# A change to a kernel

A Trainium2 kernel in raw Bass. Each change is traced through the code before it is run; then its result is given, and at the end why.

## The inputs

From the reference program:

~~~python
D_MODEL = 1024
BATCH = 1
SEQ = 512
DEPTH = 2
N_META = 16
N_EVEN = (DEPTH + 1) // 2
N_ODD = DEPTH // 2
LRU_WIDTH = D_MODEL // 2
LRU_HEADS = 4
LRU_HEAD_DIM = LRU_WIDTH // LRU_HEADS
CONV_WIDTH = 4
LRU_C = 8.0
MLA_HEADS = 8
MLA_NOPE = 64
MLA_ROPE = 32
MLA_V = 64
MLA_Q_RANK = D_MODEL // 4
MLA_KV_RANK = D_MODEL // 8
ATTN_BLOCK = 128
EVEN_IN = 2 * LRU_WIDTH + MLA_Q_RANK + MLA_KV_RANK + MLA_ROPE
EVEN_MIX = LRU_WIDTH + MLA_HEADS * MLA_V
RET_HEADS = 4
RET_QK_DIM = D_MODEL // RET_HEADS
RET_V_DIM = 2 * RET_QK_DIM
RET_CHUNK = 128
RET_IN = 2 * RET_HEADS * RET_QK_DIM + 2 * RET_HEADS * RET_V_DIM
RET_MIX = RET_HEADS * RET_V_DIM
D_FF = 4 * D_MODEL
ROPE_BASE = 10000.0
DN_ALPHA = (2 * DEPTH) ** 0.25
DN_BETA = (8 * DEPTH) ** -0.25
EPS = 1e-5
NEG_INF = -1e30
N_MIXERS = 2
N_CONV_LAYERS = (DEPTH + N_MIXERS - 1) // N_MIXERS
N_ATTN_LAYERS = DEPTH // N_MIXERS
CONV_WIDTH_2 = 3
N_HEADS = 16
KV_LATENT = 128
N_IDX_HEADS = 8
IDX_DIM = 64
TOPK_MAX = 256
def setup_inputs(seed=0):
    out = dict(first_inputs(seed))
    for name, value in second_inputs(seed + 1).items():
        if name != "x":
            out[name + "_2"] = value
    return out
def setup_inputs(seed=0):
    import zlib
    import numpy as np
    out = dict(_drawn_inputs(seed))
    spreads = {}
    factors = {'ev_b_rg_a': 8.0,
     'ev_b_rg_x': 8.0,
     'ev_q_norm_g': 8.0,
     'ev_kv_norm_g': 8.0,
     'kv_norm_g_2': 8.0,
     'kidx_ln_g_2': 8.0,
     'kidx_ln_b_2': 8.0,
     'router_bg_2': 8.0,
     'router_be_2': 7.974}
    for name, (base, spread) in spreads.items():
        noise = np.random.default_rng([zlib.crc32(name.encode()), seed]).standard_normal(out[name].shape)
        drawn = base * np.exp(spread * noise) if base else spread * noise
        out[name] = __import__('jax').numpy.asarray(drawn.astype(out[name].dtype))
    for name, factor in factors.items():
        out[name] = (out[name] * factor).astype(out[name].dtype)
    return out
~~~

## The kernel

This version passes the check below. Parts that the changes do not touch are left out, as marked.

~~~python
import math
from contextlib import ExitStack
import numpy as np
import concourse.bass as bass
from concourse import mybir
F = mybir.dt.float32
FR = mybir.dt.float32r
U = mybir.dt.uint32
I = mybir.dt.int32
ALU = mybir.AluOpType
ACT = mybir.ActivationFunctionType
AX = mybir.AxisListType.X
T1 = 528
T2 = 512
# ... lines 15 to 20 left out
ARC = 17664
TT = [(0, 128), (128, 128), (256, 128), (384, 128), (512, 16)]
CAP = 64
# ... lines 24 to 29 stand in the diff
         ("ev_kv_norm_g", 1), ("conv_k_2", 24)]
GROWS = ["ln1_g_2", "ln1_b_2", "ln2_g_2", "ln2_b_2"]
class Queue:
# ... lines 33 to 43 left out
    def quiet(self, fn, waits=()):
        self.ops.append((fn, list(waits), None, 0))
    def now(self):
        return (self.sem, self.n)
def program(nc, A, out, stop=None, dbg=None, parts=(1, 2)):
    ctx = ExitStack()
    with ctx:
# ... lines 51 to 54 left out
        PE, AC, DV, PO, SP = (Queue(sem(n)) for n in ("pe", "act", "dve", "pool", "sp"))
        compute = (PE, AC, DV, PO)
# ... lines 57 to 68 left out
        tmpA = sb("tmpA", [128, 6, T1])
# ... lines 70 to 75 left out
        class Arena:
            def __init__(self):
                self.at = 0
            def take(self, *dims, parts=128):
                n = 1
                for d in dims:
                    n *= d
                v = AR[0:parts, self.at:self.at + n]
                self.at += n
                assert self.at <= ARC, self.at
                if len(dims) == 2:
                    v = v.rearrange("p (a b) -> p a b", a=dims[0])
                if len(dims) == 3:
                    v = v.rearrange("p (a b c) -> p a b c", a=dims[0], b=dims[1])
                return v
# ... lines 91 to 98 left out
        def mm(o, l, r, start, stop, w=(), sig=False):
            f = lambda e: e.matmul(o, l, r, start=start, stop=stop, skip_group_check=True)
            if sig:
                return PE.q(f, w)
            PE.quiet(f, w)
        def tp(o, i, w=(), sig=False):
            k = i.shape[0]
            f = lambda e: e.transpose(o, i, ident[0:k, 0:k])
            if sig:
                return PE.q(f, w)
            PE.quiet(f, w)
# ... lines 110 to 113 left out
        def cp(E, o, i, *w):
            if E is AC:
                return E.q(lambda e: e.copy(o, i), w)
            return E.q(lambda e: e.tensor_copy(o, i), w)
# ... lines 118 to 125 left out
        def recip(o, i, *w):
            return DV.q(lambda e: e.reciprocal(o, i), w)
# ... lines 128 to 133 left out
        def barrier():
            marks = [E.now() for E in compute]
            for E in compute:
                E.quiet(None, marks)
            return marks
        class Landing:
            def __init__(self, name):
                self.sem = sem(name)
                self.n = 0
                self.free = []
            def load(self, E, o, i, *w):
                self.n += 16
                E.q(lambda e: e.dma_start(o, i), list(w) + self.free, sem=self.sem, by=16)
                return (self.sem, self.n)
        slots = [Landing(f"slot{i}") for i in range(NSLOT)]
        turn = [0]
        def load(srcs):
            i = turn[0] % NSLOT
            turn[0] += 1
            s = slots[i]
            o = srcs[0][1].shape[1]
            wide = sum(x[1].shape[2] for x in srcs)
            v = ring[:, i, 0:o * wide].rearrange("p (o n) -> p o n", o=o)
            at = 0
            for c, (q, src) in enumerate(srcs):
                n = src.shape[2]
                tok = s.load(SP, v[:, :, at:at + n], src)
                at += n
            s.free = []
            return v, tok, s
        def chunk(W, r0, nr, c0, nc_):
            return (None, W[r0:r0 + nr, c0:c0 + nc_].rearrange("(o p) n -> p o n", p=128))
# ... lines 166 to 184 left out
        unit = Turns(units)
# ... lines 186 to 212 left out
        def fetch(n):
            while len(got) < n:
                W, r0, kn, c0, width = plan[made[0] + len(got)]
                got.append(load([chunk(W, r0, kn * 128, c0, width)]))
        def pump():
            while len(ahead) < NWS - 1 and made[0] < len(plan):
                W, r0, kn, c0, width = plan[made[0]]
# ... lines 220 to 238 left out
        def dense(W, K, cols, rhs, evac, T, r0=0, unit=unit):
            def take(kg, j):
                hi, lo, wt_, p, what = ahead.pop(0)
                assert what[1:] == (r0 + 128 * kg, c0 + j), (what, r0, kg, c0, j)
                return hi, lo, wt_, p
            def step(k, kn, kg, part, uu, m):
                u, uw = uu
                hi, lo, wt_, p = part
                xh, xl, xw_ = rhs(kg + k)
                for n, (a_, b_) in enumerate(((hi, xh), (hi, xl), (lo, xh))):
                    for o, a, b in split(u, T, 0, m):
                        t = mm(o, a_[:, k, :], b_[:, a:b], kg + k == 0 and n == 0, kg + k == K - 1 and n == 2,
                               xw_ + wt_ + (uw if kg == 0 else []), sig=(k == kn - 1 and n == 2 and b == T))
                p.free = [t]
                return t
            for c0, width in cols:
                tiles = [(j, min(128, width - j)) for j in range(0, width, 128)]
                us = [unit() for _ in tiles]
                for kg in range(0, K, 8):
                    kn = min(8, K - kg)
                    done = []
                    if kg == 0 and c0 == cols[0][0] and len(tiles) == 2:
                        pump()
                        ps_ = [take(kg, j) for j, _ in tiles]
                        for k in range(kn):
                            done = [step(k, kn, kg, p, uu, m) for p, uu, (j, m) in zip(ps_, us, tiles)]
                    for i, (uu, (j, m)) in enumerate(zip(us, tiles)):
                        pump()
                        if done:
                            t = done[i]
                        else:
                            part = take(kg, j)
                            for k in range(kn):
                                t = step(k, kn, kg, part, uu, m)
                        if kg + kn == K:
                            pump()
                            uu[0].free = evac((c0 + j) // 128, uu[0], t)
        def dense_tok(W, K, cols, lhs, evac, *w):
            w = list(w)
            for c0, width in cols:
                us = [unit() for _ in range(2)]
                for kg in range(0, K, 8):
                    kn = min(8, K - kg)
                    if callable(W):
                        v, tok, s = load(W())
                    else:
                        v, tok, s = load([chunk(W, kg * 128, kn * 128, c0, width)])
                    for t in range(4):
                        u, uw = us[t // 2]
                        o = u.ap[:, 512 * (t % 2):512 * (t % 2) + width]
                        for k in range(kn):
                            q = mm(o, lhs(kg + k)[:, 128 * t:128 * t + 128], v[:, k, :],
                                   kg + k == 0, kg + k == K - 1, w + [tok] + (uw if kg == 0 else []),
                                   sig=(k == kn - 1))
                            w = []
                        if kg + kn == K:
                            u.free = u.free + evac(c0, t, o, q)
                    s.free = [q]
# ... lines 297 to 303 left out
        for name, n in VROWS:
            a = A[name]
            a = a if len(a.shape) == 2 else a[0]
            if name == "ev_conv_w" or name == "conv_k_2":
                src = a.rearrange("w (r c) -> (w r) c", c=128)
            else:
                src = a.rearrange("l (r c) -> (l r) c", c=128)
# ... lines 311 to 318 left out
        for E in compute:
# ... lines 320 to 330 left out
        def dump(name, ap):
            if dbg is not None and name in dbg:
                marks = [E.now() for E in compute]
                land = Landing("dbg_" + name)
                t = land.load(SP, dbg[name], ap, *marks)
                SP.quiet(None, [t])
                for E in compute:
                    E.quiet(None, [t])
        so_ = Landing("out")
        s_misc = Landing("misc")
        S, Q, SQ0, SQ1, MU, RS = (tmpA[:, i, :] for i in range(6))
# ... lines 342 to 366 left out
        def ln_apply(state, gname, bname, l):
            ub, wb = unit()
            for c, (x, y, w) in enumerate(((S, hT[:, 7, :], state["c"]), (Q, SQ1, state["d"]))):
                for i in range(5):
                    a, o = min(128 * i, 400), ub.ap[:, 5 * c + i:5 * c + i + 1]
                    mm(o, x[:, a:a + 128], onesn[:, 0:1], True, False, wb + [w[0]])
                    tb = mm(o, y[:, a:a + 128], onesn[:, 0:1], False, True, [w[1]], sig=(c == 1 and i == 4))
# ... lines 374 to 413 left out
        def xpose_in(dst_fn, src_fn, nf, wait):
            for f in range(nf):
                u, w = unit()
                for i, (t0, tn) in enumerate(TT):
                    t = tp(u.ap[:, t0:t0 + tn], src_fn(f, i), w + wait, sig=(i == 4))
# ... lines 419 to 443 left out
        if 1 in parts:
# ... lines 445 to 462 left out
            marks = [PE.now()]
# ... lines 464 to 477 left out
            W = A["ev_w_in"][0]
# ... lines 479 to 578 left out
            dense(W, 8, CX[:4], h_rhs, ev0, T1, unit=main)
            v, tok, s = load([chunk(W, 0, 1024, 1408, 32)])
            u, w = side()
            for k in range(8):
                for o, a, b in split(u, T1, 64, 96):
                    t = mm(o, v[:, k, :], hT[:, k, a:b], k == 0, k == 7, [tok] + w, sig=(k == 7))
# ... lines 585 to 587 left out
            vu, tu, su = load([chunk(A["ev_w_uq"][0], 0, 256, 0, 768)])
            vk, tkk, sk = load([chunk(A["ev_w_ukv"][0], 0, 128, 0, 1024)])
            vk = vk[:, 0, :]
            dense(W, 8, CX[4:], h_rhs, ev0, T1, unit=main)
            marks = [E.now() for E in compute]
            for E in (AC, DV, PO):
                E.quiet(None, marks)
            PE.quiet(None, [lru["q"], lru["kv"]])
            for c in range(4):
                hk[c] = parts_of(HS[:, 0, c, :], HS[:, 1, c, :], XC[:, c, :])
            AC.quiet(None, hk[3])
            DV.quiet(None, hk[3])
            PO.quiet(None, hk[3])
            dump("kpe", kpe[64:96, :])
            ar.at = 0
            KT = ar.take(8, T1)
            ar.at = base0
            QH = ar.take(8, T1)
# ... lines 606 to 608 left out
            OT = tmpA[:, 0:5, 0:512]
            tkt, tqh = {}, {}
            tr = None
            rots = (tmpA[0:96, 5, :], P0[0:96, 0, :])
            rotf = [[], []]
            for h in range(8):
                qh = QH[:, h, :]
                u, w = unit()
                for k in range(2):
                    for o, a, b in split(u, T1, 0, 96):
                        t = mm(o, vu[:, k, 96 * h:96 * h + 96], pQ[:, k, a:b], k == 0, k == 1, w + [tu], sig=(k == 1))
                q = cp(AC, halves(qh[0:96, :]), whole(u, T1, 0, 96), t)
                u.free = [q]
                u, w = unit()
                for o, a, b in split(u, T1, 0, 64):
                    t = mm(o, vk[:, 128 * h:128 * h + 64], pKV[:, a:b], True, True, w + [tkk], sig=True)
# ... lines 625 to 627 left out
                u, w = unit()
                for o, a, b in split(u, T1, 0, 96):
                    t = mm(o, rmat[0:96, 0:96], qh[0:96, a:b], True, True, w + [q], sig=True)
# ... lines 631 to 633 left out
                a2 = tt(PO, qh[0:96, :], qh[0:96, :], C96[0:96, :], ALU.mult, t)
                tqh[h] = tt(DV, qh[0:96, :], qh[0:96, :], rot, ALU.add, a1, a2)
                rotf[h % 2] = [tqh[h]]
            for i, (t0, tn) in enumerate(TT):
                u, w = unit()
                t = mm(u.ap[0:tn, 0:512], pKV[:, t0:t0 + tn],
# ... lines 640 to 651 left out
            kb = Turns([Unit(0), Unit(1)])
            tb_ = Turns([Bank(4), Bank(5)])
            ob = Turns([Bank(6), Bank(7)])
            PE.quiet(None, first)
            def scores(x):
                h, i = x // 5, x % 5
                t0, tn = TT[i]
                n_ = t0 + tn
                u, w = kb()
                for lo, hi in ((0, min(n_, 512)), (512, n_)):
                    if hi > lo:
                        q = mm(u.ap[0:tn, lo:hi], QH[0:96, h, t0:t0 + tn], KT[0:96, h, lo:hi], True, True,
                               w + tkt[h] + [tqh[h]], sig=True)
                held["s", x] = (u, q)
            def soft(x):
                i = x % 5
                t0, tn = TT[i]
                n_ = t0 + tn
                u, q = held["s", x]
                negm, den, inv = (sm[0:tn, c + x % 10:c + x % 10 + 1] for c in (20, 30, 40))
                dg = u.ap[0:tn, t0:n_]
                a = tt(DV, dg, dg, tri[0:tn, 0:tn], ALU.add, q)
                a = rmax(negm, u.ap[0:tn, 0:n_], a)
                a = ts(DV, negm, negm, -SC, None, ALU.mult, None, a)
                p = P0[0:tn, x % 3, 0:n_]
# ... lines 677 to 683 stand in the diff
                n = tn * (i + 1)
                u, w = tb_()
                for j in range(i + 1):
# ... lines 687 to 697 left out
            def weigh(x):
# ... lines 699 to 703 left out
                for j in range(i + 1):
                    jn = TT[j][1]
                    q = mm(u.ap[0:tn, 64 * i:64 * i + 64], PT[0:jn, x % 2, j * tn:j * tn + tn],
# ... lines 707 to 716 left out
            def turn_out(f):
                u, w = kb()
                for i, (t0, tn) in enumerate(TT):
                    t = tp(u.ap[:, t0:t0 + tn], OT[0:tn, i, 128 * f:128 * f + 128], w + [held["z", 2 * f + 1]],
# ... lines 721 to 733 stand in the diff
                    turn_out(x // 10 - 1)
            pump()
            turn_out(3)
            units[0].free, units[1].free = (v.free for v in kb.items)
            units[2].free = [x for v in tb_.items for x in v.free]
            units[3].free = [x for v in ob.items for x in v.free]
            dump("yev", HSf)
            st = ln_state()
            dense(A["ev_w_out"][0], 8, C4, h_rhs, ln_evac(st), T1)
            ln_apply(st, "ln_mix_g", "ln_mix_b", 0)
            dump("h1", hT[:, :, :])
            def mlp(l):
# ... lines 746 to 759 left out
                for hf in range(2):
                    dense(A["mlp_w1"][l], 8, [(2048 * hf + 256 * i, 256) for i in range(8)], h_rhs, up, T1)
                    dense(A["mlp_w2"][l], 16, C4, lambda k: (BR[:, 0, k, :], BR[:, 1, k, :], bk[k]),
# ... lines 763 to 765 left out
            dump("h2", hT[:, :, :])
# ... lines 767 to 772 left out
            vT = tmpA[:, 0:4, :]
            ta0, ta1 = tmpA[:, 4, :], tmpA[:, 5, :]
# ... lines 775 to 778 left out
            s_m2 = Landing("misc2")
            tcr = s_m2.load(PO, cR, A["c_ropeR"][0], *[E.now() for E in compute])
            tcr = s_m2.load(PO, sR, A["c_ropeR"][1])
            W = A["od_w_in"][0]
            s_d = Landing("decay")
            for h in range(4):
                qt = {}
                tD = s_d.load(PO, Dt, A["c_decay"][h], *[E.now() for E in compute])
# ... lines 787 to 792 left out
                dense(W, 8, [(256 * h, 256), (1024 + 256 * h, 256)], h_rhs, evq, T1)
                m1 = [E.now() for E in compute]
                for E in (AC, DV, PO):
                    E.quiet(None, m1)
# ... lines 797 to 819 left out
                dense(W, 8, [(2048 + 512 * h, 256), (2048 + 512 * h + 256, 256), (4096 + 512 * h, 256),
                             (4096 + 512 * h + 256, 256)], h_rhs, evv, T1)
                for i, (t0, tn) in enumerate(TT):
                    u, w = unit()
                    for f in range(4):
                        t = tp(u.ap[0:tn, 128 * f:128 * f + 128], vT[:, f, t0:t0 + tn],
# ... lines 826 to 831 left out
                for j, (j0, jn) in enumerate(TT):
                    u, w = unit()
                    for k in range(2):
                        for lo, hi in ((j0, min(512, T1)), (512, T1)):
                            if hi > lo:
                                t = mm(u.ap[0:jn, lo:hi], qk[:, 2 + k, j0:j0 + jn], qk[:, k, lo:hi], k == 0, k == 1,
# ... lines 838 to 842 left out
                for f in range(4):
                    u, w = unit()
                    for j, (j0, jn) in enumerate(TT):
                        for o, lo, hi in split(u, T1):
                            a = max(lo, j0)
                            if a < hi:
                                t = mm(o[:, a - lo:264], vt[0:jn, j, 128 * f:128 * f + 128], sT[0:jn, j, a:hi], j == 0,
# ... lines 850 to 852 left out
                m0 = [E.now() for E in compute]
# ... lines 854 to 859 left out
                def scaled(h=h):
                    u, w = unit()
                    for o, lo, hi in split(u, T1):
                        t = mm(o, ones, ta0[:, lo:hi], True, True, w + [held["sq"]], sig=True)
                    r = act(halves(ta0), whole(u, T1), ACT.Sqrt, t, scale=1.0 / 512, bias=eps5)
                    u.free = [r]
                    r = recip(ta1, ta0, r)
# ... lines 867 to 883 left out
            dense(A["od_w_out"][0], 16, C4, lambda k: yk[k], ln_evac(st), T1)
            ln_apply(st, "ln_mix_g", "ln_mix_b", 1)
            dump("h3", hT[:, :, :])
            mlp(1)
            dump("h4", hT[:, :, :])
        else:
            t = s_misc.load(SP, hT[:, :, :], A["hT_in"])
            turn_vectors()
            for E in compute:
                E.quiet(None, [t])
            for k in range(8):
                hk[k] = parts_of(HS[:, 0, k, :], HS[:, 1, k, :], hT[:, k, :])
        if 2 in parts:
            marks = barrier()
# ... lines 898 to 900 left out
            base = ar.at
            s_gb = Landing("gb")
            Xd = nc.dram_tensor("x_rows", (512, 1024), F, kind="Internal").ap()
            Yd = nc.dram_tensor("y_rows", (1024, 1024), F, kind="Internal").ap()
            Bd = nc.dram_tensor("bias_rows", (16, 640), F, kind="Internal").ap()
            s_xd = Landing("xd")
            s_bd = Landing("bd")
            def xT(k):
                return hT[:, k, 16:T1]
            def x_rhs(k):
                return HS[:, 0, k, 16:T1], HS[:, 1, k, 16:T1], hk[k]
            def spread(a, off, n, parts=128):
                return bass.AP(a.tensor, off, [[0, parts], [1, n]])
            def backwards(a):
                (p, _), (_, n) = a.ap
                return bass.AP(a.tensor, a.offset + n - 1, [[p, 128], [-1, n]])
            def grid(a, *dims):
                return bass.AP(a.tensor, a.offset, [a.ap[0]] + [list(d) for d in dims])
            s_gr = Landing("grow")
            for i, name in enumerate(GROWS):
                tgr = s_gr.load(PO, vrow[16 * i:16 * i + 16, :], A[name].rearrange("l (r c) -> (l r) c", c=128),
                                *(marks if i == 0 else []))
            u, w = unit()
# ... lines 924 to 928 left out
            ts(DV, r64, iota[:, 0:64], -1.0, 64.0, ALU.mult, ALU.add)
            tvt2 = ts(DV, r8, iota[:, 0:8], -1.0, 8.0, ALU.mult, ALU.add)
# ... lines 931 to 936 stand in the diff
            for t4 in range(4):
                for hf in range(2):
                    u, w = unit()
# ... lines 940 to 943 left out
            def out_proj(W, K, rhs):
                waiting = []
                free = [[], []]
                def turn():
                    m, y, a = waiting.pop(0)
                    u, w = unit()
# ... lines 950 to 953 left out
                    r = stt(x, x, ALPHA, u.ap[:, 0:512].rearrange("p (a b) -> p a b", a=4), ALU.mult, ALU.add, q,
                            *xready[0])
# ... lines 956 to 960 left out
                def ev(m, u, t):
                    if waiting:
                        turn()
                    y = tmpA[:, m % 2, 0:512]
# ... lines 965 to 967 left out
                dense(W, K, C4, rhs, ev, T2)
# ... lines 969 to 978 left out
            def centred(t, a, b):
                st, mv, rs = stats(t)
                b = recip(rs, rs, b)
# ... lines 982 to 985 left out
            def turn_x(l, kind, parts, w):
                us = [unit() for _ in range(4)]
                uw = [x for _, w_ in us for x in w_]
                bank = [us[f // 2][0].ap[:, 512 * (f % 2):512 * (f % 2) + 512] for f in range(8)]
                marks = [E.now() for E in (PE, AC, DV)]
                AC.quiet(None, marks)
                DV.quiet(None, marks)
# ... lines 993 to 998 left out
                for f in range(8):
                    g, b = (VT2[:, c + 8 * l + f:c + 8 * l + f + 1] for c in (32 * kind, 32 * kind + 16))
                    if f % 2:
                        a = act(xT(f), bank[f], ACT.Identity, qs[3, f], scale=g, bias=b)
                    else:
                        a = ts(DV, xT(f), bank[f], g, b, ALU.mult, ALU.add, qs[3, f])
# ... lines 1005 to 1016 stand in the diff
                ub = ar.take(2, 514)
                mset(PO, ub[:, :, 0:2], 0.0)
                W = A["conv_w_in_2"][0]
                held = {}
                prev = [[], []]
                def ev(m, u, t):
                    i = m % 2
                    if 8 <= m < 16:
                        held["c", i] = cp(AC, tmpA[:, i, 0:512], u.ap[:, 0:512], t, *prev[i])
                        return [held["c", i]]
                    if m >= 16:
                        f = m - 16
                        a = tt(DV, ub[:, i, 2:514], tmpA[:, i, 0:512], u.ap[:, 0:512], ALU.mult, t, held["c", i], *prev[i])
                        v = tmpA[:, 2 + i, 0:512]
                        b = ts(DV, v, ub[:, i, 0:512], vec("conv_k_2", f), None, ALU.mult, None, a, PO.now())
# ... lines 1032 to 1035 left out
                    a = tt(DV, tmpA[:, 2 + i, 0:512], tmpA[:, 2 + i, 0:512], u.ap[:, 0:512], ALU.mult, t, held["v", i])
                    hi, lo = YS[:, 0, m, 0:512], YS[:, 1, m, 0:512]
                    yk[m] = (hi, lo, parts_of(hi, lo, tmpA[:, 2 + i, 0:512], a))
                    prev[i] = yk[m][2]
                    return [a]
                dense(W, 8, CC, x_rhs, ev, T2)
                return out_proj(A["conv_w_out_2"][0], 8, lambda k: yk[k])
            def dsa_mixer():
                ar.at = base - 2048
                oB = ar.take(8, 512)
                oT = [hT[:, k, 0:512] for k in range(8)] + [oB[:, k, :] for k in range(8)]
                madd = ar.take(4, 512)
                ckvT = ar.take(512)
                ckv = ar.take(4, 128)
                kix = ar.take(4, 72)
                kT = ar.take(512)
# ... lines 1052 to 1062 stand in the diff
                tg3 = s_g3.load(SP, G3[:, 192:256], spread(A["kidx_ln_b_2"], 0, 64))
                rb, oh = tmpA[0:32, 0, 0:16], tmpA[0:32, 1:3, 0:320]
                s_g3.load(SP, rb, A["rel_bias_2"])
                s_g3.load(SP, tmpA[0:32, 1, 0:320], A["c_onehot"][:, 0:320])
                toh = s_g3.load(SP, tmpA[0:32, 2, 0:320], A["c_onehot"][:, 320:640])
                u, w = unit()
                for i in range(2):
                    t = mm(u.ap[0:16, 512 * i:512 * i + 320], rb, oh[:, i, :], True, True, w + [toh], sig=True)
                q = cp(DV, tmpA[0:16, 3:5, 0:320], u.ap[0:16, :].rearrange("p (a b) -> p a b", a=2)[:, :, 0:320], t)
                u.free = [q]
                tbd = s_bd.load(SP, Bd.rearrange("h (a b) -> h a b", a=2), tmpA[0:16, 3:5, 0:320], q)
                def ev_tok(c0, t, o, q):
                    a = cp(AC, ckv[:, t, :], o[:, 0:128], q)
                    b = cp(AC, kix[:, t, :], o[:, 128:200], q)
                    ss = sm[:, 160 + t:161 + t]
                    c = act(sc[:, 0:128], ckv[:, t, :], ACT.Square, a, acc=ss)
                    r = act(sm[:, 168 + t:169 + t], ss, ACT.Sqrt, c, scale=1.0 / 128, bias=eps6)
                    r = recip(sm[:, 168 + t:169 + t], sm[:, 168 + t:169 + t], r)
                    held[t] = stt(ckv[:, t, :], ckv[:, t, :], sm[:, 168 + t:169 + t], G3[:, 0:128], ALU.mult, ALU.mult, r, c, tg3)
# ... lines 1082 to 1086 left out
                    r = recip(sm[:, 185:186], sm[:, 184:185], r)
                    r = ts(DV, kix[:, t, 0:64], kix[:, t, 0:64], sm[:, 182:183], sm[:, 185:186], ALU.subtract, ALU.mult, r, s)
                    r = tt(DV, kix[:, t, 0:64], kix[:, t, 0:64], G3[:, 128:192], ALU.mult, r)
                    r = tt(DV, kix[:, t, 0:64], kix[:, t, 0:64], G3[:, 192:256], ALU.add, r)
                    held["k", t] = r
# ... lines 1092 to 1098 stand in the diff
                    return [a]
                dense(W, 8, [(2176, 256), (2432, 256)], x_rhs, ev_qi, T2)
                u, w = unit()
                for t in range(4):
                    q = tp(u.ap[:, 128 * t:128 * t + 128], ckv[:, t, :], w + [held[t]], sig=(t == 3))
                tck = cp(AC, ckvT, u.ap[:, 0:512], q)
                for t in range(4):
                    q = tp(u.ap[0:64, 512 + 128 * t:640 + 128 * t], kix[:, t, 0:64], [held["k", t]], sig=(t == 3))
# ... lines 1107 to 1112 stand in the diff
                prev = []
                rl = (tmpA[:, 0, 0:512], tmpA[:, 1, 0:512])
                rlw = [[q for q in ()], []]
                rlw = [[(s_bd.sem, s_bd.n)], [(s_bd.sem, s_bd.n)]]
                for i in range(1, 4):
                    n = 128 * (i + 1)
                    for h in range(8):
                        p = 64 * (h % 2)
                        u, w = unit()
                        q = mm(u.ap[:, 0:n], qi[p:p + 64, h // 2, 128 * i:128 * i + 128], kT[p:p + 64, 0:n], True, True,
                               w + qall + [tkt], sig=True)
# ... lines 1124 to 1179 stand in the diff
                    n = 128 * (r + 1)
                    u, q = held["s", x]
                    p = P[:, x % 3, 0:n]
                    c = 192 + 4 * (x % 3)
                    mx, den, inv = sm[:, c:c + 1], sm[:, c + 1:c + 2], sm[:, c + 2:c + 3]
                    a = stt(p, u.ap[:, 0:n], SC, backwards(TB[:, h % 4, 0:n]), ALU.mult, ALU.add, q, held["tb", h],
                            *pw[x % 3])
# ... lines 1187 to 1196 stand in the diff
                    r = x % 4
                    n = 128 * (r + 1)
                    u, w = tb_()
# ... lines 1200 to 1206 left out
                def weigh(x):
# ... lines 1208 to 1211 left out
                    for j in range(r + 1):
                        q = mm(u.ap[:, 128 * r:128 * r + 128], ckv[:, j, :], PT[:, x % 2, 128 * j:128 * j + 128], j == 0,
                               j == r, w + [held["t", x]], sig=(j == r))
                    ptw[x % 2] = [q]
# ... lines 1216 to 1231 stand in the diff
                yk = {}
                for k in range(16):
                    H_ = (HS, YS)[k // 8]
                    hi, lo = H_[:, 0, k % 8, 0:512], H_[:, 1, k % 8, 0:512]
                    yk[k] = (hi, lo, parts_of(hi, lo, oT[k]))
                return out_proj(A["attn_w_out_2"][0], 16, lambda k: yk[k])
            def moe(l):
                ar.at = base
# ... lines 1240 to 1245 left out
                ar.at = base
                yl = ar.take(6, 1024)
                at = [0]
                flat = tmpA[:, :, :].rearrange("p a b -> p (a b)")
                def tk(n):
                    v = flat[:, at[0]:at[0] + n]
                    at[0] += n
                    assert at[0] <= 6 * T1
# ... lines 1254 to 1259 stand in the diff
                ext, inc, ovb, jk = tk(64), tk(64), tk(64), tk(64)
                Pk, Bk = big[:, 0:256].rearrange("p (a b) -> p a b", a=2), em[:, 0:2 * NB].rearrange("p (a b) -> p a b", a=2)
                g8, oh, x8 = tk(32), tk(32), tk(32)
                m1, m2, gv, ev_, gs, t4, x4 = (tk(4) for _ in range(7))
                eif, pos, ovk, qv, bl = (tk(8) for _ in range(5))
                wt = sm[:, 200 + 8 * l:208 + 8 * l]
                idv, idw, idx_ = tk(NB), tk(NB), tk(NB)
                oe = tk(16)
# ... lines 1268 to 1284 stand in the diff
                r8b, r64b = grid(r8, (0, 4), (1, 8)), grid(r64, (0, 4), (1, 64))
                def v48(a):
# ... lines 1287 to 1316 left out
                u, w = unit()
                for t in range(5):
                    o = u.ap[:, 64 * t:64 * t + 64]
                    for i in range(min(t + 1, 4)):
                        q = mm(o, lstr if i == t else ones, Es[:, i, :], i == 0, i == min(t, 3), w + [es], sig=True)
# ... lines 1322 to 1334 left out
                x = DV.now()
# ... lines 1336 to 1347 left out
                u, w = unit()
                wr = [[], []]
                for c in range(8):
# ... lines 1351 to 1353 left out
                    q = mm(u.ap[:, 0:NB], P, B, c == 0, c == 7, w + [a, b], sig=True)
# ... lines 1355 to 1363 left out
                PO.quiet(None, [tig, (s_xd.sem, s_xd.n), mz])
# ... lines 1365 to 1368 left out
                b = recip(wt[:, 0:4], t4, b)
# ... lines 1370 to 1379 left out
                s_g = [Landing(f"g{l}{i}") for i in range(NG)]
                s_s = [Landing(f"s{l}{i}") for i in range(3)]
# ... lines 1382 to 1384 left out
                def gather(b, dst, s, *w):
                    s.n += 16
                    PO.q(lambda e: e.indirect_dma_start(dst, None, Xh, bass.IndirectOffsetOnAxis(ap=ig[:, b:b + 1], axis=0),
                                                        bounds_check=1023, oob_is_err=False), list(w), sem=s.sem, by=16)
                    return (s.sem, s.n)
                def scatter(b, src, s, *w):
                    s.n += 16
                    PO.q(lambda e: e.indirect_dma_start(Yh, bass.IndirectOffsetOnAxis(ap=isc[:, b:b + 1], axis=0), src, None,
                                                        bounds_check=2047, oob_is_err=False), list(w), sem=s.sem, by=16)
                    return (s.sem, s.n)
                def turn_rows(src, dst, w, wdst):
                    v = src.rearrange("s (p o) -> s o p", o=4)
                    u, uw = unit()
# ... lines 1398 to 1402 left out
                def up(xs, w1, w3, dst, w, wdst):
                    u, uw = unit()
                    for k in range(8):
                        for c, (v, tok) in enumerate((w1, w3)):
                            q = mm(u.ap[CAP * c:CAP * c + CAP, 512 * c:512 * c + 256], xs[:, k % 4, CAP * (k // 4):CAP * (k // 4) + CAP],
# ... lines 1408 to 1441 left out
                def rows(W):
                    return W.rearrange("(h p o) n -> p h (o n)", h=2, o=4)
                def w13(e):
                    r = []
                    for W in (EW1, EW3):
                        v, t, s = load([(None, rows(W[e]))])
# ... lines 1448 to 1451 left out
                PO.quiet(None, [tisc])
                st = {}
                xw, xTw, hw, hTw, yw = {}, {}, {}, {}, {}
                for e in range(-1, 65):
# ... lines 1456 to 1471 left out
                    if e == 2:
                        for t in range(4):
                            act(X[:, t, :], X[:, t, :], ACT.Identity, (s_xd.sem, s_xd.n), *xready[0], scale=ALPHA)
                        xready[0] = [AC.now()]
# ... lines 1476 to 1482 left out
                PO.quiet(None, [yw[61][0], yw[62][0], yw[63][0]])
                marks = barrier()
                regs = {}
                region = {E: sem(f"r{l}{i}") for i, E in enumerate(compute)}
                s_ow = Landing(f"ow{l}")
                s_og = Landing(f"og{l}")
                s_os = Landing(f"os{l}")
                SP.quiet(None, marks)
                for E in (PE, AC, DV, PO, SP):
                    def rd(e, E=E):
                        regs[E] = e.value_load(oei[0:1, 15:16], min_val=0, max_val=NOV)
                    E.quiet(rd, [over[0]])
                saved = {E: (E.sem, E.n) for E in compute}
                for E in compute:
# ... lines 1497 to 1500 left out
                for j in range(NOV):
                    for E in (PE, AC, DV, PO, SP):
                        E.ops.append(("if", lambda E=E, j=j: regs[E] > j, None, 0))
                    b = 64 + j
                    for c, Wt in enumerate((EW1, EW3, EW2)):
                        def ld(e, c=c, Wt=Wt, j=j):
                            if c == 0:
                                regs["x"] = e.value_load(oei[0:1, j:j + 1], min_val=0, max_val=63)
                            W = Wt[bass.ds(regs["x"], 1), :, :]
                            if c == 2:
                                return e.dma_start(ovw[:, c, :], W.rearrange("a (p o) n -> (a p) (o n)", o=2))
                            return e.dma_start(ovw[:, c, :].rearrange("p (h m) -> p h m", h=2),
                                               W.rearrange("a (h p o) n -> p (a h) (o n)", h=2, o=4))
                        s_ow.n += 16
                        SP.q(ld, last, sem=s_ow.sem, by=16)
# ... lines 1516 to 1518 left out
                    _, h = up(xgT[:, 0], (ovw[:, 0, :].rearrange("p (o n) -> p o n", o=8), tw),
# ... lines 1520 to 1523 left out
                    PO.quiet(None, [t])
                    pz = mset(PO, sm[:, 240:241], 0.0)
                    last = [pz]
                    for E in (PE, AC, DV):
                        E.quiet(None, last)
                    for E in (PE, AC, DV, PO, SP):
                        E.ops.append(("endif", None, None, 0))
                for E in compute:
# ... lines 1532 to 1537 left out
            def combine(l, last):
# ... lines 1539 to 1541 left out
                s_y = [Landing(f"y{l}{i}") for i in range(4)]
# ... lines 1543 to 1545 left out
                def close(t):
                    b = centred(t, *part[t])
                    if last:
                        b = tt(DV, X[:, t, :], X[:, t, :], GB[:, 0, :], ALU.mult, b, tg)
                        b = tt(PO, X[:, t, :], X[:, t, :], GB[:, 1, :], ALU.add, b, tg)
                        so_.load(SP, out[0, 128 * t:128 * t + 128, :], X[:, t, :], b)
                    ready.append(b)
                for t in range(4):
                    y0, y1 = yl[:, 2 * (t % 3), :], yl[:, 2 * (t % 3) + 1, :]
                    s_y[t].load(SP, y0, Yd[128 * t:128 * t + 128, :], *(tend + (toks[t - 3] if t >= 3 else [])))
                    ty = s_y[t].load(SP, y1, Yd[512 + 128 * t:640 + 128 * t, :])
                    a = stt(X[:, t, :], y0, wt[:, t:t + 1], X[:, t, :], ALU.mult, ALU.add, ty, twt, *xready[0])
                    b = stt(X[:, t, :], y1, wt[:, 4 + t:5 + t], X[:, t, :], ALU.mult, ALU.add, a)
                    toks.append([b])
                    bn(t, 0, b)
                    part[t] = mean_rs(t, bn(t, 1, b))
# ... lines 1562 to 1569 stand in the diff
            finish_mix("x1", 0, conv_mixer())
            turn_x(0, 1, True, combine(0, False))
            dump("x2", X[:, :, :])
            finish_mix("x3", 1, dsa_mixer())
            combine(1, True)
        SP.quiet(None, [(so_.sem, so_.n)])
# ... lines 1576 to 1601 left out
        def _(e):
            run(SP, e)
        @block.tensor
        def _(e):
            run(PE, e)
        @block.scalar
        def _(e):
            run(AC, e)
        @block.vector
        def _(e):
            run(DV, e)
        @block.gpsimd
        def _(e):
            run(PO, e)
def constants():
# ... lines 1617 to 1633 left out
    def angles(half):
        inv = np.power(f(10000.0), (-np.arange(half, dtype=f) / f(half)).astype(f)).astype(f)
        return (np.arange(T1, dtype=f)[None, :] * inv[:, None]).astype(f)
# ... lines 1637 to 1653 left out
_INS = ["x", "meta_tokens", "ev_w_in", "ev_conv_w", "ev_conv_b", "ev_w_rg_a", "ev_b_rg_a", "ev_w_rg_x",
# ... lines 1655 to 1657 left out
        "attn_w_out_2", "rel_bias_2", "router_wg_2", "router_bg_2", "router_we_2", "router_be_2", "exp_w1_2",
# ... lines 1659 to 1675 left out
~~~

## The check

Each version is built for the chip and then run in the instruction-level simulator with its race detector on. The run must end, and the outputs must be finite and agree with the reference within bounds. A version can fail by a data race, a semaphore race, a deadlock, NaN or inf, wrong values, a read of memory that it has not written, or a refusal by the build. The simulator fills memory that was never written with NaN and refuses most reads of bytes that still belong to an earlier tile.

## Change 1, to the kernel above

~~~diff
--- before.py
+++ after.py
@@ -24,6 +24,7 @@
 NOV = 15
 NB = 64 + NOV
 NG = 4
+AHEAD = 7
 BIG = 4096.0
 VROWS = [("ln_mix_g", 16), ("ln_mix_b", 16), ("ln_mlp_g", 16), ("ln_mlp_b", 16), ("ev_conv_w", 16),
          ("ev_conv_b", 4), ("ev_b_rg_a", 4), ("ev_b_rg_x", 4), ("ev_lru_lambda", 4), ("ev_q_norm_g", 2),
@@ -677,7 +678,7 @@
                 e1 = act(p, u.ap[0:tn, 0:n_], ACT.Exp, a, *pw[x % 3], scale=SC, bias=negm, acc=den)
                 u.free = [e1]
                 held["p", x] = e1
-                held["r", x] = recip(inv, den, e1)
+                held["n", x] = (inv, den)
             def turned(x):
                 i = x % 5
                 tn = TT[i][1]
@@ -721,13 +722,15 @@
                            sig=(i == 4))
                 hk[4 + f] = parts_of(HS[:, 0, 4 + f, :], HS[:, 1, 4 + f, :], u.ap[:, 0:T1], t)
                 u.free = hk[4 + f]
-            for x in range(-2, 40):
-                if x + 2 < 40:
-                    scores(x + 2)
+                kb.n += 1
+            for x in range(-3, 40):
+                if x + 3 < 40:
+                    scores(x + 3)
+                if 0 <= x + 2 < 40:
+                    soft(x + 2)
                 if 0 <= x + 1 < 40:
                     turned(x + 1)
-                if x + 2 < 40:
-                    soft(x + 2)
+                    held["r", x + 1] = recip(*held["n", x + 1], held["p", x + 1])
                 if x >= 0:
                     weigh(x)
                 if x > 10 and x % 10 == 1:
@@ -931,6 +934,9 @@
             for E in (AC, DV):
                 E.quiet(None, [tvt2])
             xready = [[]]
+            xfree = [[]]
+            xtok = [None, None]
+            bias_tok = {}
             def load_gb(g, b, l, *w):
                 s_gb.load(SP, GB[:, 0, :], spread(g, 1024 * l, 1024), *w)
                 return s_gb.load(SP, GB[:, 1, :], spread(b, 1024 * l, 1024))
@@ -1005,12 +1011,12 @@
                     if parts:
                         hk[f] = parts_of(HS[:, 0, f, 16:T1], HS[:, 1, f, 16:T1], xT(f), a)
                     us[f // 2][0].free = us[f // 2][0].free + [a]
+                    xtok[f % 2] = a
                 tg = load_gb(A[GROWS[2 * kind]], A[GROWS[2 * kind + 1]], l, *(xready[0] or marks))
                 for t in range(4):
                     b = tt(PO, X[:, t, :], X[:, t, :], GB[:, 0, :], ALU.mult, qs[t, 7], w[t], tg)
                     b = tt(PO, X[:, t, :], X[:, t, :], GB[:, 1, :], ALU.add, b)
                 xready[0] = [b]
-                return [E.now() for E in (AC, DV)]
             def conv_mixer():
                 ar.at = base
                 yk = {}
@@ -1052,11 +1058,13 @@
                 G3 = ar.take(256)
                 sub = ar.at
                 qi = ar.take(4, 512)
-                sc = ar.take(512)
-                wk = ar.take(512)
+                scs = [None] + [ar.take(128 * (i + 1)) for i in range(1, 4)]
+                sc = scs[1]
+                wk = tmpA[:, 2, 0:512]
                 m8 = ar.take(8)
+                TB = ar.take(4, 512)
                 W = A["attn_w_in_2"][0]
-                t0 = [E.now() for E in compute]
+                t0 = xfree[0]
                 s_g3 = Landing("g3")
                 tg3 = s_g3.load(SP, G3[:, 0:128], spread(A["kv_norm_g_2"], 0, 128), *t0)
                 tg3 = s_g3.load(SP, G3[:, 128:192], spread(A["kidx_ln_g_2"], 0, 64))
@@ -1092,7 +1100,7 @@
                     held["w", t] = ts(DV, kix[:, t, 64:72], kix[:, t, 64:72], 8.0 ** -0.5, None, ALU.mult, None, b)
                     return [a, b]
                 held = {}
-                dense_tok(lambda: [chunk(W, 0, 1024, 2048, 128), chunk(W, 0, 1024, 2688, 72)], 8, [(0, 200)], xT, ev_tok)
+                dense_tok(lambda: [chunk(W, 0, 1024, 2048, 128), chunk(W, 0, 1024, 2688, 72)], 8, [(0, 200)], xT, ev_tok, *xtok)
                 def ev_qi(m, u, t):
                     a = cp((DV, AC)[m % 2], qi[:, m - 17, :], u.ap[:, 0:512], t)
                     held["q", m - 17] = a
@@ -1107,6 +1115,17 @@
                 a = cp(AC, kT[0:64, :], u.ap[0:64, 512:1024], q)
                 b = cp(AC, kT[64:128, :], u.ap[0:64, 512:1024], q)
                 u.free = [b]
+                s_tb = [Landing(f"tb{i}") for i in range(4)]
+                tbw = [[] for _ in range(4)]
+                def load_tb(h):
+                    i = h % 4
+                    src = bass.AP(Bd.tensor, 640 * h, [[1, 128], [1, 512]])
+                    held["tb", h] = s_tb[i].load(PO, TB[:, i, :], src, tbd, *tbw[i])
+                def ev_q(m, u, t):
+                    held[m] = cp(AC, oT[m], u.ap[:, 0:512], t)
+                    return [held[m]]
+                def project(hp, unit):
+                    dense(W, 8, [(256 * hp, 256)], x_rhs, ev_q, T2, unit=unit)
                 tkt = b
                 tm0 = cp(DV, madd[:, 0, 0:128], tri)
                 qall = [held["q", i] for i in range(4)]
@@ -1124,56 +1143,46 @@
                         a = act(rl[h % 2][:, 0:n], u.ap[:, 0:n], ACT.Relu, q, *rlw[h % 2], scale=0.125)
                         u.free = [a]
                         wc = kix[:, i, 64 + h:65 + h]
+                        sc = scs[i]
                         if h == 0:
                             s = ts(DV, sc[:, 0:n], rl[0][:, 0:n], wc, None, ALU.mult, None, a, held["w", i])
                         else:
                             s = stt(sc[:, 0:n], rl[h % 2][:, 0:n], wc, sc[:, 0:n], ALU.mult, ALU.add, a, s)
                         rlw[h % 2] = [s]
                     s = tt(DV, sc[:, n - 128:n], sc[:, n - 128:n], tri, ALU.add, s)
-                    src = sc
+                    held["sc", i] = s
+                AC.quiet(None, [PE.now(), *xready[0]])
+                for h in range(4):
+                    load_tb(h)
+                rounds = 0
+                for i in range(1, 4):
+                    n = 128 * (i + 1)
+                    src = scs[i]
+                    s = held["sc", i]
                     for r in range(16):
                         s = DV.q(lambda e, src=src, n=n: e.max(m8, src[:, 0:n]), [s])
                         s = DV.q(lambda e, src=src, n=n: e.match_replace(wk[:, 0:n], m8, src[:, 0:n], SENT), [s])
                         src = wk
+                        rounds += 1
+                        if rounds % AHEAD == 1 and rounds // AHEAD < 8:
+                            project(rounds // AHEAD, unit)
+                            hps = rounds // AHEAD + 1
                     s = ts(DV, madd[:, i, 0:n], wk[:, 0:n], SENT, NEG, ALU.not_equal, ALU.mult, s)
-                    tmadd = s
                 barrier()
-                dump("madd", madd[:, 3:4, :])
-                dump("ckv", ckv[:, :, :])
-                ar.at = sub
-                qh = ar.take(4, 512)
-                TB = ar.take(4, 512)
                 P, PT = tmpA[:, 0:3, 0:512], tmpA[:, 3:5, 0:512]
-                s_tb = [Landing(f"tb{i}") for i in range(4)]
                 SC = 128.0 ** -0.5
-                held = {}
-                qw = [[] for _ in range(4)]
-                tbw = [[] for _ in range(4)]
                 pw = [[], [], []]
                 ptw = [[], []]
                 kb = Turns([Bank(0), Bank(1)])
                 tb_ = Turns([Bank(2), Bank(3)])
                 ob = Turns([Bank(4), Bank(5)])
                 qb = Turns([Bank(6), Bank(7)])
-                marks = barrier()
-                def ev_q(m, u, t):
-                    a = cp(AC, qh[:, m % 4, :], u.ap[:, 0:512], t, *qw[m % 4])
-                    held[m] = a
-                    return [a]
-                def project(hp):
-                    for h in (2 * hp, 2 * hp + 1):
-                        i = h % 4
-                        src = bass.AP(Bd.tensor, 640 * h, [[1, 128], [1, 512]])
-                        held["tb", h] = s_tb[i].load(PO, TB[:, i, :], src, tbd, *(marks + tbw[i]))
-                    dense(W, 8, [(256 * hp, 256)], x_rhs, ev_q, T2, unit=qb)
                 def scores(x):
                     h, r = x // 4, x % 4
                     n = 128 * (r + 1)
                     u, w = kb()
-                    q = mm(u.ap[:, 0:n], qh[:, h % 4, 128 * r:128 * r + 128], ckvT[:, 0:n], True, True, w + [held[h]],
+                    q = mm(u.ap[:, 0:n], oT[h][:, 128 * r:128 * r + 128], ckvT[:, 0:n], True, True, w + [held[h]],
                            sig=True)
-                    if r == 3:
-                        qw[h % 4] = [q]
                     held["s", x] = (u, q)
                 def soft(x):
                     h, r = x // 4, x % 4
@@ -1187,10 +1196,15 @@
                     u.free = [a]
                     if r == 3:
                         tbw[h % 4] = [a]
+                        if h + 4 < 16:
+                            load_tb(h + 4)
                     m = madd[:, r, 0:n]
                     a = DV.q(lambda e: e.tensor_tensor_reduce(p, p, m, 1.0, SENT, ALU.add, ALU.max, mx), [a])
                     a = ts(DV, mx, mx, -1.0, None, ALU.mult, None, a)
                     e1 = act(p, p, ACT.Exp, a, bias=mx, acc=den)
+                    held["e", x] = (p, inv, den, e1)
+                def weights(x):
+                    p, inv, den, e1 = held["e", x]
                     a = recip(inv, den, e1)
                     held["p", x] = ts(DV, p, p, inv, None, ALU.mult, None, a, e1)
                 def turned(x):
@@ -1216,16 +1230,17 @@
                     if r == 3:
                         a = cp(AC, oT[h], u.ap[:, 0:512], q)
                         u.free = [a]
-                project(0)
-                for x in range(-2, 64):
-                    if x + 2 < 64:
-                        if (x + 2) % 8 == 4 and (x + 2) // 8 < 7:
-                            project((x + 2) // 8 + 1)
-                        scores(x + 2)
+                for x in range(-3, 64):
+                    if x + 3 < 64:
+                        if hps < 8 and (x + 3) % 8 == 4:
+                            project(hps, qb)
+                            hps += 1
+                        scores(x + 3)
+                    if 0 <= x + 2 < 64:
+                        soft(x + 2)
                     if 0 <= x + 1 < 64:
+                        weights(x + 1)
                         turned(x + 1)
-                    if x + 2 < 64:
-                        soft(x + 2)
                     if x >= 0:
                         weigh(x)
                 barrier()
@@ -1254,6 +1269,7 @@
                     return v
                 lg = tk(4 * 72).rearrange("p (a b) -> p a b", a=4)
                 bb = tk(72)
+                tbb = bias_tok[l]
                 em, big, E_ = tk(256), tk(512), tk(512)
                 Es = tk(256).rearrange("p (a b) -> p a b", a=4)
                 cum = tk(320).rearrange("p (a b) -> p a b", a=5)
@@ -1268,17 +1284,13 @@
                 ig = smu[:, 32:32 + NB]
                 isc = smu[:, 128:128 + NB]
                 oei = smu[:, 240 + 16 * l:256 + 16 * l].bitcast(I)
-                t0 = [E.now() for E in (PE, AC, DV)]
-                s_b = Landing(f"rb{l}")
-                s_b.load(SP, bb[:, 0:8], spread(A["router_bg_2"], 8 * l, 8), *t0)
-                tbb = s_b.load(SP, bb[:, 8:72], spread(A["router_be_2"], 64 * l, 64))
                 s_xd.load(PO, Xd.rearrange("(t p) n -> p t n", p=128), X[:, :, :], *xready[0])
                 def ev_r(c0, t, o, q):
                     held[t] = tt(DV, lg[:, t, :], o, bb, ALU.add, q, tbb)
                     return [held[t]]
                 held = {}
                 dense_tok(lambda: [chunk(A["router_wg_2"][l], 0, 1024, 0, 8), chunk(A["router_we_2"][l], 0, 1024, 0, 64)],
-                          8, [(0, 72)], xT, ev_r)
+                          8, [(0, 72)], xT, ev_r, *xtok)
                 mz = mset(PO, xg[:, :, :], 0.0)
                 la = [held[t] for t in range(4)]
                 G = lg[:, :, 0:8]
@@ -1562,8 +1574,13 @@
                     if t > 0:
                         close(t - 1)
                 close(3)
+                xfree[0] = [E.now() for E in compute]
                 return ready
             def finish_mix(name, l, w):
+                s_b = Landing(f"rb{l}")
+                bb = tmpA[:, 0, 288:360]
+                s_b.load(SP, bb[:, 0:8], spread(A["router_bg_2"], 8 * l, 8), *[E.now() for E in compute])
+                bias_tok[l] = s_b.load(SP, bb[:, 8:72], spread(A["router_be_2"], 64 * l, 64))
                 part = [mean_rs(t, bn(t, 1, w)) for t in range(4)]
                 turn_x(l, 0, False, [centred(t, *p) for t, p in enumerate(part)])
                 dump(name, X[:, :, :])
~~~

### Trace

1. Hunks in order.
 - `AHEAD = 7`.
 - Even attention: `recip` leaves `soft` and follows `turned`; `kb.n += 1` in `turn_out`; scores run three ahead, soft two ahead. Touches `kb` units 0 and 1, `P0` slots x%3, `sm` columns 20 to 49.
 - New `xfree`, `xtok`, `bias_tok`; `turn_x` records `xtok` and returns nothing.
 - `dsa_mixer`: three `scs` tiles, `wk` in tmpA row 2, `TB` allocated earlier, `t0 = xfree[0]`, `dense_tok` takes `*xtok`.
 - Projections go into `oT`, emitted during the top-k rounds; one AC wait is added; `load_tb` runs on PO.
 - DSA head loop goes three deep, with a separate `weights`.
 - Router bias is loaded in `finish_mix` to tmpA[:, 0, 288:360]; `combine` sets `xfree`.

2. Even attention, score units. Trip x=-3 runs scores(0); x=-2 runs scores(1), soft(0); x=-1 runs scores(2), soft(1), turned(0), recip(0). Does scores(2) reuse unit 0 too early? soft(0) was emitted one trip before and set `u.free = [e1]`, so its w holds that token. At x=36, scores(39) uses the unit of 37, whose soft ran at x=35. The last trips, x=37 to 39, only drain the pipeline.

3. Does `turn_out` break the alternation? At x=11, scores(14) has taken unit 0 and its soft has not been emitted. The next turn gives unit 1, whose soft(13) is emitted, so `turn_out` gets a valid free list. An ordinary turn would then hand unit 0 to scores(15) with a stale free list; `kb.n += 1` skips it, and scores(15) takes unit 1 and waits on `hk[4 + f]`. The body of Turns is left out; the line takes `n` as its turn count.

4. Even attention, slots. soft(x+2) writes P0 slot (x+2)%3, last held by x-1, whose turned was emitted two trips earlier. The den and inv columns repeat after ten. `recip(*held["n", x + 1], held["p", x + 1])` waits the Exp that writes den, and weigh(x+1) comes one trip later, after `held["r", x + 1]` exists. The bodies that set `pw` are left out. The depth of three slots holds.

5. `xtok`: who orders PE's read of hT in the two `dense_tok` calls? Writes of xT(f) alternate DV (even f) and AC (odd f). xtok ends as the tokens of f=6 and f=7, each engine's last, and the Trainium skill's PSUM page says ScalarE and VectorE queues are strict FIFO, with increments attached to completion. `w + [tok]` puts both on the first matmul, and PE runs matmuls in program order. This replaces the wait formerly inherited through SP.

6. Router bias. In moe, `lg` takes 4*72=288 floats and `bb` follows at 288:360, inside row 0 of width 528. That equals `tmpA[:, 0, 288:360]`. The load waits `E.now()` of all compute after the mixer has been emitted, so `out_proj` reads of rows 0 and 1 are done. Could lg be written early? ev_r waits tbb, which stands behind those same marks. The printed lines of `turn_x` and `centred` touch no tmpA; lines 982-985 and 993-998 are left out. Key `bias_tok[l]` is set before moe in `finish_mix`; the moe call itself stands in left-out lines.

7. Arena space in DSA, relative to base: start -2048, oB 4096, madd 2048, ckvT 512, ckv 512, kix 288, kT 512, G3 256 gives sub = 6176. qi makes 8224, scs 256+384+512=1152 makes 9376, m8 makes 9384, TB makes 11432. The old peak was 6176+4096=10272. If base holds X (4096) and GB (2048), it is 6144 and the total 17576 floats, 70304 bytes, against ARC 17664 floats, 70656 bytes. The base lines are left out; with that base 352 bytes remain.

8. Old users of the reused arena. `t0 = xfree[0]` is taken after `close(3)`, so every read of yl is covered. G3 loads wait on it. The dense_tok weight loads follow on SP, so AC writes of ckv and kix come after tok. TB is written by PO after tbd, and tbd follows q, toh and t0. The tmpA loads of rb and oh also follow t0, and combine's tmpA users are before it. GB is still read by PO in turn_x after xfree; does any early writer hit it? Only oB, at base-2048, taken up in step 9.

9. Projected queries in `oT`. For h<8 this is hT[:, k, 0:512], read by PE in dense_tok and by parts_of in turn_x. `AC.quiet(None, [PE.now(), *xready[0]])` precedes every ev_q; dense waits hk, which closes parts_of. For h>=8 it is oB, apparently over GB; xready is PO's last GB multiply-add, and AC waits it too. Is a query overwritten by its output before use? weigh at r=3 copies on AC after its PE token q, and scores(4h+3) precedes that on PE. The x=0 and x=60 cases both keep that order.

10. Round schedule. rounds runs 1 to 48; rounds%7==1 hits 1, 8, 15, 22, 29, 36, 43, giving hp 0 to 6 and hps=7. At x+3=4, `project(7, qb)` uses Banks 6 and 7; heads 14 and 15 are needed at x+3=56. The dense order stays qi then 0 to 7, as `what` is asserted. The `unit` projections precede `barrier()`, so the new Bank objects with empty free lists start clean.

11. Top-k scratch. wk in row 2 overlies oh, read by PE before DV's cp that waits t. rl uses rows 0 and 1. P takes row 2 only after the barrier. Reuse across i: match_replace for i=2 waits the max token, which on the counting DV semaphore stands after the madd `ts` that read wk. m8 readers were waited by that `ts`. scs[1] was written by AC Square; DV's first write waits a later AC token.

12. `held` is no longer reset. held[0..3] hold ckv tokens until project(0) and project(1) overwrite them, before any scores(x). held["w"], ["q"] and ["k"] do not collide with "s", "e", "p", "tb".

13. TB refills: soft at r=3 sets `tbw = [a]`, the stt that reads TB, then load_tb(h+4) waits it. Each slot has its own semaphore, reaching 64 after four loads, and a refill is issued only after the prior 16 was consumed.

14. DSA depth: soft(x+2) uses P and sm slot (x-1)%3. weights(x-1) and turned(x-1) are already emitted and covered by pw; mx and den writes follow that stt. scores(x+3) reuses the bank of x+1, freed by soft(x+1). Every wait names an op emitted earlier, so no cycle forms.

15. No printed line yields a fault. The riskiest new access is the AC write of queries over hT and the likely GB area, closed by the AC wait on `PE.now()` and `xready[0]`. The remaining doubt is the arena margin and unprinted bodies. The forecast is that the check will pass.

Verdict before the run: it passes the check (chance of passing: 83 in 100).

### Result

The version passed the check.

## Why change 1 passed

A near version failed with a data race:

~~~text
RaceCondition: Single-core race (core 0)
READ(sb_hT) without proper synchronization with prior op WRITE(sb_hT) which is DVE instruction #970, but this READ is only synchronized with DVE instructions through #969.
[cut]
~~~

From that version to this one:

~~~diff
--- before.py
+++ after.py
@@ -936,4 +936,5 @@
             xready = [[]]
             xfree = [[]]
+            xtok = [None, None]
             bias_tok = {}
             def load_gb(g, b, l, *w):
@@ -1011,4 +1012,5 @@
                         hk[f] = parts_of(HS[:, 0, f, 16:T1], HS[:, 1, f, 16:T1], xT(f), a)
                     us[f // 2][0].free = us[f // 2][0].free + [a]
+                    xtok[f % 2] = a
                 tg = load_gb(A[GROWS[2 * kind]], A[GROWS[2 * kind + 1]], l, *(xready[0] or marks))
                 for t in range(4):
@@ -1016,5 +1018,4 @@
                     b = tt(PO, X[:, t, :], X[:, t, :], GB[:, 1, :], ALU.add, b)
                 xready[0] = [b]
-                return [E.now() for E in (AC, DV)]
             def conv_mixer():
                 ar.at = base
@@ -1100,5 +1101,5 @@
                     return [a, b]
                 held = {}
-                dense_tok(lambda: [chunk(W, 0, 1024, 2048, 128), chunk(W, 0, 1024, 2688, 72)], 8, [(0, 200)], xT, ev_tok)
+                dense_tok(lambda: [chunk(W, 0, 1024, 2048, 128), chunk(W, 0, 1024, 2688, 72)], 8, [(0, 200)], xT, ev_tok, *xtok)
                 def ev_qi(m, u, t):
                     a = cp((DV, AC)[m % 2], qi[:, m - 17, :], u.ap[:, 0:512], t)
@@ -1290,5 +1291,5 @@
                 held = {}
                 dense_tok(lambda: [chunk(A["router_wg_2"][l], 0, 1024, 0, 8), chunk(A["router_we_2"][l], 0, 1024, 0, 64)],
-                          8, [(0, 72)], xT, ev_r)
+                          8, [(0, 72)], xT, ev_r, *xtok)
                 mz = mset(PO, xg[:, :, :], 0.0)
                 la = [held[t] for t in range(4)]
~~~

The place most easily broken is the read of `hT` by PE in `dense_tok`. Its operand is `xT(k)`, that is `hT[:, k, 16:T1]`, written in `turn_x` alternately by `act(xT(f), ...)` on AC and `ts(DV, xT(f), ...)` on DV. The change removes the waits that used to stand in front: `t0 = [E.now() for E in compute]` in `dsa_mixer`, taken after `turn_x`, and `t0 = [E.now() for E in (PE, AC, DV)]` in `moe`. Both fed SP loads ahead of the weight loads, so PE's wait on `tok` likely carried them. The new `t0 = xfree[0]` is recorded in `combine`, before `turn_x` writes.

In this version `xtok[f % 2] = a` keeps the last DV write (f=6) and the last AC write (f=7), and `*xtok` puts both on the first matmul. In-order queues, stated by the Trainium skill's PSUM page, cover the earlier f.

The near version lacked exactly these lines. Its message reports a read of `sb_hT` ordered only through DVE #969 while the write is #970. That the reader is a `dense_tok` matmul, and the write one of the even-f `ts` writes of `turn_x`, follows from the differing lines; the cut message names neither, nor which f or which of the two calls.

On a chip. No chip run of this version is shown, and a pass in the simulator leaves that open.

The trace in hindsight. The forecast was right. Step 5 decided it: it names the alternating writers, both tokens, and the inherited SP wait that was removed.

Step 8's "Only oB, at base-2048" asks which early writer hits GB. If GB is the last 2048 floats below base, it holds, since the tiles after `oB` lie above base; the lines that place GB are left out.

The total in step 7 (17576 against 17664, 88 floats or 352 bytes) rests on a guessed base; the pass settles that the space fits. Steps 3, 4 and 6 lean on left-out bodies of Turns, `turned` and `turn_x`; the pass settles those for the simulator. Step 9's "apparently over GB" is likewise a guess.

To carry over. When a change drops or moves earlier a wait in front of a load, check which later reads on another engine were ordered only through that load, and that each engine writing the operand has its last token on the first such read.
